# A change to a kernel

A Trainium2 kernel in Tile. Each change is traced through the code before it is run; then its result is given, and at the end why.

## The inputs

From the reference program:

~~~python
D_MODEL = 1024
BATCH = 1
SEQ = 1024
DEPTH = 1
ATT_HEADS = 8
ATT_KV_HEADS = 2
ATT_HEAD_DIM = 64
ATT_GROUP = ATT_HEADS // ATT_KV_HEADS
WINDOW = 128
ATT_BLOCK = 128
RET_HEADS = 4
RET_KEY_DIM = 128
RET_VAL_DIM = 256
RET_CHUNK = 128
D_FF = -(-8 * D_MODEL // (3 * 256)) * 256
EPS = 1e-6
ATT_Q_W = ATT_HEADS * ATT_HEAD_DIM
ATT_KV_W = ATT_KV_HEADS * ATT_HEAD_DIM
RET_QK_W = RET_HEADS * RET_KEY_DIM
RET_V_W = RET_HEADS * RET_VAL_DIM
IN_WIDTHS = (ATT_Q_W, ATT_KV_W, ATT_KV_W, RET_QK_W, RET_QK_W, RET_V_W, RET_V_W, D_MODEL, D_MODEL)
D_IN = sum(IN_WIDTHS)
kernel_name = "hybrid_swa_sink_alibi_retention_gated_swiglu"
_drawn_inputs = setup_inputs
def setup_inputs(seed: int = 0) -> dict:
    key = jax.random.key(seed)
    ks = jax.random.split(key, 16)
    f32 = jnp.float32
    def w(k, shape, fan_in):
        return jax.random.normal(k, shape, f32) * (fan_in ** -0.5)
    return {
        "x": jax.random.normal(ks[0], (BATCH, SEQ, D_MODEL), f32),
        "norm_mix": 1.0 + 0.02 * jax.random.normal(ks[1], (DEPTH, D_MODEL), f32),
        "w_in": w(ks[2], (DEPTH, D_MODEL, D_IN), D_MODEL),
        "att_sinks": 0.5 * jax.random.normal(ks[3], (DEPTH, ATT_HEADS), f32),
        "ret_gn_gain": 1.0 + 0.02 * jax.random.normal(ks[4], (DEPTH, RET_V_W), f32),
        "w_att_o": w(ks[5], (DEPTH, ATT_Q_W, D_MODEL), ATT_Q_W),
        "w_ret_o": w(ks[6], (DEPTH, RET_V_W, D_MODEL), RET_V_W),
        "w_out": w(ks[7], (DEPTH, D_MODEL, D_MODEL), D_MODEL),
        "norm_ffn": 1.0 + 0.02 * jax.random.normal(ks[8], (DEPTH, D_MODEL), f32),
        "w_gate": w(ks[9], (DEPTH, D_MODEL, D_FF), D_MODEL),
        "w_up": w(ks[10], (DEPTH, D_MODEL, D_FF), D_MODEL),
        "w_down": w(ks[11], (DEPTH, D_FF, D_MODEL), D_FF),
        "final_norm": 1.0 + 0.02 * jax.random.normal(ks[12], (D_MODEL,), f32),
    }
def setup_inputs(seed=0):
    import zlib
    import numpy as np
    out = dict(_drawn_inputs(seed))
    spreads = {}
    factors = {'norm_mix': 3.416,
     'att_sinks': 35.392,
     'ret_gn_gain': 8.0,
     'norm_ffn': 12.333,
     'final_norm': 8.352}
    for name, (base, spread) in spreads.items():
        noise = np.random.default_rng([zlib.crc32(name.encode()), seed]).standard_normal(out[name].shape)
        drawn = base * np.exp(spread * noise) if base else spread * noise
        out[name] = __import__('jax').numpy.asarray(drawn.astype(out[name].dtype))
    for name, factor in factors.items():
        out[name] = (out[name] * factor).astype(out[name].dtype)
    return out
~~~

## The kernel

This version passes the check below. Parts that the changes do not touch are left out, as marked.

~~~python
from contextlib import ExitStack
import numpy as np
import concourse.bass as bass
import concourse.tile as tile
from concourse import mybir
from concourse.masks import make_identity
from concourse._compat import with_exitstack
F32 = mybir.dt.float32
F32R = mybir.dt.float32r
AF = mybir.ActivationFunctionType
ALU = mybir.AluOpType
P = 128
S = 1024
D = 1024
FF = 2816
KD = D // P
NH = 2
HT = S // NH
NB = S // P
NF = FF // P
EPS = 1e-6
@with_exitstack
def trunk(ctx, tc, xT, gmix, gffn, ggn, gfin, sinks, w_in, w_rv, w_att_o, w_ret_o, w_out,
          w_gate, w_up, w_down, c_bias, c_bias0, c_mask, c_mT, c_dt, c_dq, c_dk, outT):
# ... lines 25 to 27 left out
    const = ctx.enter_context(tc.tile_pool(name="const", bufs=1))
    sm = ctx.enter_context(tc.tile_pool(name="sm", bufs=3))
    up = ctx.enter_context(tc.tile_pool(name="up", bufs=NSLOT))
    wst = ExitStack()
    wp = wst.enter_context(tc.tile_pool(name="wp", bufs=4))
    dr = ctx.enter_context(tc.tile_pool(name="dr", bufs=1, space=bass.MemoryType.DRAM))
    pj = ctx.enter_context(tc.tile_pool(name="pj", bufs=4, space=bass.MemoryType.PSUM))
    pa = ctx.enter_context(tc.tile_pool(name="pa", bufs=4, space=bass.MemoryType.PSUM))
    def ut(name, dt=F32):
        return up.tile([P, HT], dt, tag="u", name=name)
    def bank(name):
        return pj.tile([P, 512], F32, tag="pj", name=name)
    def abank(name):
        return pa.tile([P, 512], F32, tag="pa", name=name)
    def cload(src, name, pool=None, dt=F32):
        t = (pool or const).tile(list(src.shape), dt, name=name)
        nc.gpsimd.dma_start(t, src)
        return t
    gmix_s = const.tile([P, KD], F32, name="gmix_s")
    nc.scalar.dma_start(gmix_s, gmix)
    ident = const.tile([P, P], F32, name="ident")
    make_identity(nc, ident)
    ones = const.tile([P, 1], F32, name="ones")
    nc.gpsimd.memset(ones, 1.0)
    mhalf = const.tile([P, 4], F32, name="mhalf")
    nc.gpsimd.memset(mhalf, -0.5)
    d_m1 = dr.tile([KD, NH, P, HT], F32, name="d_m1")
# ... lines 55 to 61 stand in the diff
        nc.scalar.copy(out=hi, in_=raw)
        low(lo, raw, hi, eng)
    def wpart(w, a, b=1024, eng=None):
        hi, lo, raw, src = w
        c = slice(a, min(b, src.shape[1]))
        nc.sync.dma_start(raw[:, c], src[:, c])
        split(raw[:, c], hi[:, c], lo[:, c], eng)
    def wload(src, name, defer=False):
        if len(src.shape) == 3:
            src = src.rearrange("p k c -> p (k c)")
        n = src.shape[1]
        raw = wp.tile([P, 1024], F32, tag="raw", name=name + "_r", bufs=2)
        hi = wp.tile([P, 1024], F32R, tag="whi", name=name + "_h")
        lo = wp.tile([P, 1024], F32R, tag="wlo", name=name + "_l")
        w = hi, lo, raw, src
        if not defer:
            wpart(w, 0)
        return w
    def mm3(ps, wh, wl, xh, xl, start, stop):
        nc.tensor.matmul(ps, lhsT=wh, rhs=xh, start=start, stop=False)
        nc.tensor.matmul(ps, lhsT=wh, rhs=xl, start=False, stop=False)
        nc.tensor.matmul(ps, lhsT=wl, rhs=xh, start=False, stop=stop)
    def proj_half(w, X, half, nk, name):
        wh, wl = w[:2]
        ps = bank(name)
        for k in range(nk):
            c = slice(k * P, (k + 1) * P)
            xh, xl = X[k][half]
            mm3(ps, wh[:, c], wl[:, c], xh, xl, k == 0, k == nk - 1)
        return ps
    def gained(src, g, name):
        hi = ut(name + "_h", F32R)
        lo = ut(name + "_l", F32R)
        nc.scalar.activation(hi, src, AF.Copy, scale=g)
        nc.vector.scalar_tensor_tensor(out=lo, in0=src, scalar=g, in1=hi.bitcast(F32), op0=ALU.mult, op1=ALU.subtract)
        return hi, lo
    def square_acc(acc, src, first, name):
        if first:
            nc.scalar.activation(acc, src, AF.Square)
        else:
# ... lines 102 to 114 stand in the diff
        nc.gpsimd.tensor_tensor(out=r, in0=r, in1=mhalf[:, :nb], op=ALU.pow)
        return r
    def rstd_bcast(r, n, name, bank=bank):
        nb = n // P
        psb = bank(name + "_b")
        for t in range(nb):
            nc.tensor.matmul(psb[:, t * P:(t + 1) * P], lhsT=r[:, t:t + 1].broadcast_to([P, P]), rhs=ident,
                             start=True, stop=True)
        return psb[:, :n]
    xv = xT.rearrange("(k p) (h c) -> k h p c", p=P, h=NH)
    ov = outT.rearrange("(k p) c -> k p c", p=P)
    wz = const.tile([P, 256], mybir.dt.bfloat16, name="wz")
    nc.vector.memset(wz, 0.0)
    pw = abank("warm")
    for a in range(18):
        nc.tensor.matmul(pw[:, :256], lhsT=wz[:, :P], rhs=wz, start=True, stop=True)
    hT = [[None, None] for _ in range(KD)]
    bc1 = [wp.tile([P, HT], F32, name=f"bc1{a}", bufs=1) for a in range(NH)]
    rn = const.tile([P, NB], F32, name="rn")
    wk = wload(w_in[U_AK], "wak", defer=True)
    wv = wload(w_in[U_AV], "wav", defer=True)
    wpart(wk, 0, 256)
    xs = [[None, None] for _ in range(KD)]
    lastx = [None]
    def xload(k, half):
        t = ut(f"x{k}{half}")
        lastx[0] = nc.sync.dma_start(t, xv[k, half])
        xs[k][half] = t
        hT[k][half] = gained(t, gmix_s[:, k:k + 1], f"z{k}{half}")
    def kv_step(ps, w, k, half):
        c = slice(k * P, (k + 1) * P)
        xh, xl = hT[k][half]
        mm3(ps, w[0][:, c], w[1][:, c], xh, xl, k == 0, k == KD - 1)
    W = {}
    pk_, pv_, accs = [], [], []
    region = ExitStack()
    region.enter_context(tc.manual_schedule(engines={mybir.EngineType.SP}))
    for half in range(NH):
        pk_.append(bank(f"ak_p{half}"))
        pv_.append(abank(f"av_p{half}"))
        for k in range(KD):
# ... lines 156 to 166 left out
            else:
                kv_step(pv_[half], wv, k, half)
                if k == 5:
                    rr = [rstd_sum([accs[0]], HT, "rs10", rn[:, 0:4], abank)]
# ... lines 171 to 173 left out
        if half == 1:
            after = ExitStack()
            after.enter_context(tc.issue_after(getattr(lastx[0], "ins", lastx[0])))
            W["q", 0] = wload(w_in[U_AQ], "waq0")
            region.close()
        acc = ut(f"ssq{half}")
# ... lines 180 to 184 left out
    gfin_s = cload(gfin, "gfin_s")
    sink_s = cload(sinks, "sink_s")
    dk_s = cload(c_dk, "dk_s")
    def times_rstd(out, ps, half, scale=None):
# ... lines 189 to 193 left out
    def store(dst, t):
        nc.scalar.dma_start(dst, t)
# ... lines 196 to 203 left out
    with tc.tile_pool(name="kp", bufs=1) as kp:
# ... lines 205 to 262 left out
        def s1(i, half, n2):
# ... lines 264 to 268 left out
            for m in range(2):
# ... lines 270 to 272 left out
                lo = P if n == 0 else 0
# ... lines 274 to 293 left out
            js = slice(4 * n2, 4 * n2 + 4)
# ... lines 295 to 313 left out
        def s2(i, half, n2):
            pt = abank(f"pt{i}{half}{n2}")
            for c in range(4):
                cs = slice(c * P, (c + 1) * P)
                nc.tensor.transpose(pt[:, cs], U[i, half][2][n2][:, cs], ident)
            pair = []
            for d in range(2):
# ... lines 321 to 324 left out
                hi = ut(f"pmh{i}{half}{n2}{d}", F32R)
                lo = ut(f"pml{i}{half}{n2}{d}", F32R)
# ... lines 327 to 329 left out
        def s3(i, half, n2):
            if n2 == 0:
                att[i][half] = ut(f"ath{i}{half}", F32R), ut(f"atl{i}{half}", F32R)
            ah, al = att[i][half]
            po = abank(f"po{i}{half}{n2}")
            for m in range(2):
# ... lines 336 to 338 left out
                for d in ds_:
                    b = n - d
                    bs = slice((b % 4) * P, (b % 4 + 1) * P)
# ... lines 342 to 345 left out
            cs = slice(n2 * 256, (n2 + 1) * 256)
# ... lines 347 to 396 left out
        for half in range(NH):
# ... lines 398 to 405 left out
    RT = {}
# ... lines 407 to 411 left out
        ps = proj_half(W["r" + which, h], hT, half, KD, f"r{which}_p{h}{half}")
# ... lines 413 to 415 left out
    def rv_chunk(h, c2):
        if c2 == 0:
            W["rv", h] = [wload(w_rv[h, s], f"wrv{h}{s}") for s in range(2)]
        ps = bank(f"rv_p{h}{c2}")
        vh = ut(f"rvh{h}{c2}", F32R)
        vl = ut(f"rvl{h}{c2}", F32R)
        for cc in range(2):
            t = 2 * c2 + cc
            oc = slice(cc * 256, (cc + 1) * 256)
            tt = slice((t % 4) * P, (t % 4 + 1) * P)
            for kk in range(KD):
                wh, wl = W["rv", h][kk // 4][:2]
                c = slice((kk % 4) * 256, (kk % 4 + 1) * 256)
                xh, xl = hT[kk][t // 4]
# ... lines 430 to 439 left out
    def r1(h, half):
        qT, kT = RT["q", h, half], RT["k", h, half]
        pk = abank(f"pk{h}{half}")
        ps = abank(f"rs{h}{half}")
        for c in range(4):
            cs = slice(c * P, (c + 1) * P)
            nc.tensor.transpose(pk[:, cs], kT[:, cs], ident)
        for c in range(4):
            cs = slice(c * P, (c + 1) * P)
# ... lines 449 to 452 left out
        hl = ut(f"sTh{h}{half}", F32R), ut(f"sTl{h}{half}", F32R)
# ... lines 454 to 457 left out
        hl = ut(f"qdh{h}{half}", F32R), ut(f"qdl{h}{half}", F32R)
        split(qd, *hl)
        RT["qd", h, half] = hl
    def vch(h, c):
        vh, vl = RT["v", h, c // 2]
        cs = slice((c % 2) * 256, (c % 2 + 1) * 256)
        return vh[:, cs], vl[:, cs]
    def r2a(h, half):
        kh, kl = RT["kn", h, half]
        for c2 in range(2):
            pst = abank(f"rst{h}{half}{c2}")
            cs_ = [c for c in (4 * half + 2 * c2, 4 * half + 2 * c2 + 1) if c < NB - 1]
            for c in cs_:
                cs = slice((c % 4) * P, (c % 4 + 1) * P)
# ... lines 472 to 484 left out
    def r2b(h, half):
        sh, sl = RT["s", h, half]
        qh, ql = RT["qd", h, half]
        ys = []
        for c2 in range(2):
# ... lines 490 to 492 left out
            for cc in range(2):
                c = 4 * half + 2 * c2 + cc
                cs = slice((c % 4) * P, (c % 4 + 1) * P)
# ... lines 496 to 514 left out
    def r3(h, half):
        ys = RT["y", h, half]
# ... lines 517 to 525 left out
    def rg_chunk(b, half):
        if half == 0:
            W["rg", b] = wload(w_in[U_RG + b], f"wrg{b}")
        ps = proj_half(W["rg", b], hT, half, KD, f"rg_p{b}{half}")
        on = ut(f"onr{b}{half}")
# ... lines 531 to 534 left out
        nc.vector.tensor_tensor(out=s, in0=s, in1=on, op=ALU.mult)
        hl = ut(f"reh{b}{half}", F32R), ut(f"rel{b}{half}", F32R)
        split(s, *hl)
        ret[b][half] = hl
    def proj_chunks(h):
        c = [lambda w=w, hf=hf: rqk_chunk(h, hf, w) for w in ("q", "k") for hf in range(NH)]
# ... lines 541 to 543 left out
    rest = [lambda b=b, hf=hf: rg_chunk(b, hf) for b in range(KD) for hf in range(NH)]
    for h in range(4):
# ... lines 546 to 549 left out
        for half in range(NH):
            r1(h, half)
            fl.pop(0)()
            r2a(h, half)
            fl.pop(0)()
            r2b(h, half)
            fl.pop(0)()
            if h == 3:
                fl.pop(0)()
            r3(h, half)
            if h < 3:
                fl.pop(0)()
    for f in rest[8:]:
        f()
    mT = [[None, None] for _ in range(KD)]
    for b in range(KD):
        w = wload(w_ret_o[b], f"wro{b}")
        for half in range(NH):
# ... lines 568 to 573 left out
            nc.vector.tensor_tensor(out=sg, in0=ps, in1=sg, op=ALU.mult)
            nc.vector.tensor_tensor(out=m1, in0=m1, in1=sg, op=ALU.add)
            hl = ut(f"mh{b}{half}", F32R), ut(f"ml{b}{half}", F32R)
            split(m1, *hl)
            mT[b][half] = hl
    gf_ = gffn_s
    hn = [[None, None] for _ in range(KD)]
    bc2 = [ut(f"bc2{half}") for half in range(NH)]
    accs2 = []
    x2t = [[None, None] for _ in range(KD)]
    WO = {}
    def wo_x(b, half):
        t = ut(f"x2{b}{half}")
        nc.sync.dma_start(t, xv[b, half])
        x2t[b][half] = t
    def wo_w(b, half):
        r = fraw(w_out[b].rearrange("p k c -> p (k c)"), f"wout{b}{half}_r")
        WO[b, half] = [fsplit(r[:, c:c + 512], f"wout{b}{half}{c}") for c in (0, 512)]
    def wo_mm(b, half):
        ps = bank(f"wo_p{b}{half}")
        for k in range(KD):
            wh, wl = WO[b, half][k // 4]
# ... lines 596 to 601 stand in the diff
        nc.vector.tensor_tensor(out=t, in0=WO.pop((b, half)), in1=t, op=ALU.add)
        store(d_x2[b, half], t)
        if b == 0:
            accs2.append([ut(f"ssq2{half}")])
        if b < KD - 2:
            square_acc(accs2[half][0], t, b == 0, f"sq2{b}{half}")
        else:
            accs2[half].append(ut(f"sq2{b}{half}"))
            nc.scalar.activation(accs2[half][-1], t, AF.Square)
    def normed(b, half):
        t = x2t[b][half]
        nc.vector.scalar_tensor_tensor(out=t, in0=t, scalar=gf_[:, b:b + 1], in1=bc2[half],
                                       op0=ALU.mult, op1=ALU.mult)
        hn[b][half] = t
    def bc2_store(half, r):
        nc.scalar.copy(out=bc2[half], in_=rstd_bcast(r, HT, f"rs2{half}"))
    NJ = KD // 2
    X7 = {q: [None] * NJ for q in ("b11", "b21", "b22", "t1", "t2", "t3", "t4")}
    def xhi(q, j, t):
        hl = ut(f"X{q}{j}h", F32R), ut(f"X{q}{j}l", F32R)
        nc.scalar.copy(out=hl[0], in_=t)
        X7[q][j] = hl
    def xlo(q, j, t):
        low(X7[q][j][1], t, X7[q][j][0])
    wst.close()
    fst = ExitStack()
    fr = fst.enter_context(tc.tile_pool(name="fr", bufs=1, reuse_waits="tile"))
    fw = fst.enter_context(tc.tile_pool(name="fw", bufs=1, reuse_waits="tile"))
    def fraw(src, name):
        t = fr.tile([P, 1024], F32, tag="fraw", name=name, bufs=4)
        nc.sync.dma_start(t, src)
        return t
    def fsplit(src, name):
        hi = fw.tile([P, 512], F32R, tag="fwh", name=name + "_h", bufs=10)
        lo = fw.tile([P, 512], F32R, tag="fwl", name=name + "_l", bufs=10)
        split(src, hi, lo)
        return hi, lo
    def fsum(a, b, name):
        t = fr.tile([P, 512], F32, tag="fsum", name=name, bufs=4)
        nc.vector.tensor_tensor(out=t, in0=a, in1=b, op=ALU.add)
        return t
    E = mybir.EngineType
    manual = ExitStack()
    manual.enter_context(tc.manual_schedule(engines={E.DVE, E.Activation, E.Pool, E.SP}))
    steps, at = [], {}
    def ahead(k, f):
        at.setdefault(max(k, 0), []).append(f)
    for half in range(NH):
        for b in range(KD):
            k = len(steps)
            ahead(k - 3, lambda b=b, half=half: wo_x(b, half))
# ... lines 653 to 671 stand in the diff
        def raw(self, key):
            c = slice(0, 1024) if key[:2] == "ra" else slice(1024, 2048)
            self.s[key] = fraw(self.src[:, c], f"{self.name}_{key}")
        def cut(self, key, src):
            self.s[key] = fsplit(src, f"{self.name}_{key}")
        def add(self, key, a, b):
            self.s[key] = fsum(a, b, f"{self.name}_{key}")
        def done(self, r, c, t):
            if self.gate:
                s = ut(f"fs{self.p}{r}{c}") if (r, c) == (0, 0) else t
                nc.scalar.activation(s, t, AF.Silu)
                SIL[self.p, r, c] = s
# ... lines 684 to 690 stand in the diff
            b = {2: 1, 3: 5}.get(k, k)
            if get:
# ... lines 693 to 699 stand in the diff
            if k == 1:
                s["p1"] = ut(n + "_p1")
                nc.scalar.copy(out=s["p1"], in_=s["b", 1])
            elif k == 2:
                self.done(0, 0, s["b", 1])
            elif k == 6:
                s["n"] = ut(n + "_n")
                tt(out=s["n"], in0=s["b", 6], in1=s["p1"], op=ALU.subtract)
            elif k == 7:
                s["m"] = ut(n + "_m")
                tt(out=s["m"], in0=s["n"], in1=s["b", 7], op=ALU.add)
            else:
                r, c = {5: (1, 1), 4: (1, 0), 3: (0, 1)}[k]
                t = ut(f"{n}_c{k}")
                if k == 5:
                    tt(out=t, in0=s["m"], in1=s["b", 5], op=ALU.subtract)
                elif k == 4:
                    tt(out=t, in0=s["m"], in1=s["b", 4], op=ALU.add)
                else:
                    tt(out=t, in0=s["b", 5], in1=s["n"], op=ALU.subtract)
                self.done(r, c, t)
        def prep(self, k, rb):
            s = self.s
            if k == 1:
                self.cut("a11", s[rb][:, A11])
            elif k == 2:
                self.cut("a12", s[rb][:, A12])
            elif k == 6:
                self.cut("w2", s["s2"])
            elif k == 7:
                self.cut("w3", s["s3"])
            elif k == 5:
                self.cut("w1", s["s1"])
            elif k == 4:
# ... lines 734 to 736 left out
        def sums(self, k, rb):
            s = self.s
            if k == 1:
                self.add("s1", s["ra"][:, A21], s["ra"][:, A22])
            elif k == 2:
                self.add("s2", s["s1"], s[rb][:, A11])
            elif k == 3:
                self.add("s3", s["ra"][:, A21], s[rb][:, A11])
            else:
                self.add("s4", s["s2"], s[rb][:, A12])
    units = [Unit(w[p], f"f{k}{p}", p, k == "g") for p in range(NF // 2) for w, k in ((w_gate, "g"), (w_up, "u"))]
    NFILL, LEAD = 8, 6
    fsteps = []
    for i in range(NFILL):
        fsteps.append((units[i], 1))
        if i > 0:
            fsteps.append((units[i - 1], 2))
    fsteps.append((units[NFILL - 1], 2))
    for i, u in enumerate(units):
        fsteps += [(u, k) for k in ((6, 7, 5, 4, 3) if i < NFILL else (1, 6, 2, 7, 5, 4, 3))]
    for k, (u, q) in enumerate(fsteps, NWO):
        steps.append((lambda u=u, q=q: u.mm(q), lambda u=u, q=q: u.evac(q)))
        full = u not in units[:NFILL]
        rb = "rb" if full else "rc"
        if q == 1:
            ahead(k - LEAD - 3, lambda u=u: u.raw("rb"))
            if full:
                ahead(k - LEAD - 2, lambda u=u: u.raw("ra"))
                for d, i in ((1, 1), (0, 2), (-1, 3), (-3, 4)):
                    ahead(k - LEAD - d, lambda u=u, i=i: u.sums(i, "rb"))
        if q == 6 and not full:
            ahead(k - LEAD - 4, lambda u=u: u.raw("ra"))
            ahead(k - LEAD - 3, lambda u=u: u.raw("rc"))
            for d, i in ((2, 1), (1, 2), (0, 3), (-2, 4)):
                ahead(k - LEAD - d, lambda u=u, i=i: u.sums(i, "rc"))
        ahead(k - LEAD, lambda u=u, q=q, rb=rb: u.prep(q, "rb" if q in (1, 2) else rb))
    class Items:
        def __init__(self):
            self.l, self.due, self.i = [], [], 0
        def add(self, f):
            self.l.append(f)
        def split(self, q, j, t, d=2):
            n = len(self.l)
            self.due += [(n + d - 1, lambda: xhi(q, j, t())), (n + d + 1, lambda: xlo(q, j, t()))]
        def take(self, n):
            for _ in range(n):
                for f in [f for i, f in self.due if i <= self.i]:
                    f()
                self.due = [(i, f) for i, f in self.due if i > self.i]
                if self.l:
                    self.l.pop(0)()
# ... lines 788 to 792 left out
    for b in range(KD):
        late0.add(lambda b=b: normed(b, 0))
        late0.split("b21" if b % 2 else "b11", b // 2, lambda b=b: hn[b][0])
    T = [[[None] for _ in range(5)] for _ in range(NJ)]
    for j in range(NJ):
        e0, o0, e1, o1 = [lambda j=j, d=d, h=h: hn[2 * j + d][h] for h in range(NH) for d in range(2)]
        t1, t2, t3, t4 = [lambda j=j, i=i: T[j][i][0] for i in range(1, 5)]
        late1.add(lambda j=j: normed(2 * j, 1))
        late1.add(lambda j=j: normed(2 * j + 1, 1))
        late1.add(lambda j=j, a=e0, b=e1: tt2(T[j][1], None, a, b, ALU.subtract))
        late1.add(lambda j=j, a=o1, b=t1: tt2(T[j][2], f"t2_{j}", a, b, ALU.add))
        late1.split("t2", j, t2)
    for j in range(NJ):
        e0, o0, e1, o1 = [lambda j=j, d=d, h=h: hn[2 * j + d][h] for h in range(NH) for d in range(2)]
        t1, t2, t3, t4 = [lambda j=j, i=i: T[j][i][0] for i in range(1, 5)]
        late1.add(lambda j=j, a=e1, b=o1: tt2(T[j][3], None, a, b, ALU.subtract))
        late1.split("t3", j, t3)
        late1.split("t1", j, t1, 3)
    for j in range(NJ):
        e0, o0, e1, o1 = [lambda j=j, d=d, h=h: hn[2 * j + d][h] for h in range(NH) for d in range(2)]
        t1, t2, t3, t4 = [lambda j=j, i=i: T[j][i][0] for i in range(1, 5)]
# ... lines 814 to 960 stand in the diff
    dist = np.where(j <= i, i - j, i + P - j)
    bias = np.zeros((4, P, 2, P), np.float32)
    bias0 = np.zeros((4, P, 2, P), np.float32)
    for a in range(4):
        for g in range(2):
            slope = 2.0 ** -(4 * g + a + 1)
            bias[a, :, g] = -slope * dist
            bias0[a, :, g] = np.where(j <= i, -slope * dist, -1e30)
    mask = np.broadcast_to((j > i)[:, None, :], (P, 2, P)).astype(np.int32)
    mT = np.stack([(j >= i), (j < i)], 1).astype(np.float32)
    dt = np.zeros((P, 4, P), np.float32)
    dq = np.zeros((P, 4, P), np.float32)
# ... lines 973 to 981 left out
def _units(w, cols):
    k = w.shape[0] // P
    n = w.shape[1] // cols
    return w.reshape(k, P, n, cols).transpose(2, 1, 0, 3)
def _quads(w):
    k, n = w.shape[0] // (2 * P), w.shape[1] // (2 * P)
    q = w.reshape(k, 2, P, n, 2, P).transpose(3, 2, 4, 1, 0, 5)[:, :, ::-1]
    return q.reshape(n, P, 4 * k * P)
def _half_units(w, cols):
    u = _units(w, cols)
    n, _, k, _ = u.shape
    return u.reshape(n, P, 2, k // 2, cols).transpose(0, 2, 1, 3, 4)
def _layout(i):
    f = {k: np.asarray(v) for k, v in i.items()}
    W = f["w_in"][0]
# ... lines 997 to 999 left out
    win = np.concatenate([_units(m, P) for m in (ak, av, aq[:, perm], gr, ga, rq, rk, rg)])
    bias, bias0, mask, mT, dt, dq, dk = _consts()
    col = lambda v: v.reshape(-1, P).T
    return {
        "xT": f["x"].reshape(S, D).T,
        "gmix": col(f["norm_mix"][0]),
        "gffn": col(f["norm_ffn"][0]),
        "ggn": col(f["ret_gn_gain"][0]),
        "gfin": col(f["final_norm"]),
        "sinks": np.broadcast_to(f["att_sinks"], (P, 8)),
        "w_in": win,
        "w_rv": _half_units(rv, 256),
        "w_att_o": _units(f["w_att_o"][0][perm], P),
        "w_ret_o": _units(f["w_ret_o"][0], P),
# ... lines 1014 to 1020 stand in the diff
    import concourse.bacc as bacc
    from concourse.bass_utils import run_bass_kernel_spmd
    nc = bacc.Bacc("TRN2", target_bir_lowering=False, num_devices=1)
    arrays, args = {}, []
    for name, a in _layout(inputs).items():
        a = np.ascontiguousarray(a)
        arrays[f"in_{name}_dram"] = a
        args.append(nc.dram_tensor(f"in_{name}_dram", a.shape, mybir.dt.from_np(a.dtype), kind="ExternalInput").ap())
    out = nc.dram_tensor("out_0_dram", (D, S), F32, kind="ExternalOutput").ap()
    with tile.TileContext(nc) as tc:
        with tc.manual_schedule(engines={mybir.EngineType.PE}):
            trunk(tc, *args, out)
    r = run_bass_kernel_spmd(nc, [arrays], core_ids=[0])
    return np.ascontiguousarray(r.results[0]["out_0_dram"].T).reshape(1, S, D)
~~~

## The check

Each version is built for the chip and then run in the instruction-level simulator with its race detector on. The run must end, and the outputs must be finite and agree with the reference within bounds. A version can fail by a data race, a semaphore race, a deadlock, NaN or inf, wrong values, a read of memory that it has not written, or a refusal by the build. The simulator fills memory that was never written with NaN and refuses most reads of bytes that still belong to an earlier tile. Tile gives a tile its slot at its first write; tiles of one tag take their slots in the order in which the code first writes them, while other ready work may be reordered; a deadlock over slots is found when the kernel is built.

## Change 1, to the kernel above

~~~diff
--- before.py
+++ after.py
@@ -55,7 +55,8 @@
     d_gr = dr.tile([KD, NH, P, HT], F32, name="d_gr")
     d_on = dr.tile([KD, NH, P, HT], F32, name="d_on")
     d_x2 = dr.tile([KD, NH, P, HT], F32, name="d_x2")
-    d_a = dr.tile([NF, NH, P, HT], F32, name="d_a")
+    d_X = dr.tile([7, NF // 2, P, HT], F32, name="d_X")
+    d_S = dr.tile([2, KD // 2, P, NF // 2 * P], F32, name="d_S")
     def low(out, raw, hi, eng=None):
         (eng or nc.vector).tensor_tensor(out=out, in0=raw, in1=hi.bitcast(F32), op=ALU.subtract)
     def split(raw, hi, lo, eng=None):
@@ -102,13 +103,22 @@
             sq = ut(name)[:, :src.shape[1]]
             nc.scalar.activation(sq, src, AF.Square)
             nc.gpsimd.tensor_tensor(out=acc, in0=acc, in1=sq, op=ALU.add)
+    between = []
+    def tick():
+        if between:
+            between.pop(0)()
+    def rstd_mms(accs, n, name, bank=bank):
+        pss = bank(name + "_s")
+        return pss, [lambda t=t, a=a, acc=acc: nc.tensor.matmul(
+            pss[:, t:t + 1], lhsT=acc[:, t * P:(t + 1) * P], rhs=ones, start=a == 0, stop=a == len(accs) - 1,
+            skip_group_check=True) for t in range(n // P) for a, acc in enumerate(accs)]
     def rstd_sum(accs, n, name, r=None, bank=bank):
+        pss, mms = rstd_mms(accs, n, name, bank)
+        for f in mms:
+            f()
+        return rstd_end(pss, n, name, r)
+    def rstd_end(pss, n, name, r=None):
         nb = n // P
-        pss = bank(name + "_s")
-        for t in range(nb):
-            for a, acc in enumerate(accs):
-                nc.tensor.matmul(pss[:, t:t + 1], lhsT=acc[:, t * P:(t + 1) * P], rhs=ones,
-                                 start=a == 0, stop=a == len(accs) - 1)
         if r is None:
             r = sm.tile([P, 4], F32, tag="rstd", name=name + "_r")[:, :nb]
         nc.vector.tensor_scalar(out=r, in0=pss[:, :nb], scalar1=1.0 / D, scalar2=EPS, op0=ALU.mult, op1=ALU.add)
@@ -596,6 +606,8 @@
             c = slice(k % 4 * P, (k % 4 + 1) * P)
             xh, xl = mT[k][half]
             mm3(ps, wh[:, c], wl[:, c], xh, xl, k == 0, k == KD - 1)
+            tick()
+            tick()
         WO[b, half] = ps
     def wo_evac(b, half):
         t = x2t[b][half]
@@ -653,19 +665,34 @@
             ahead(k - 2, lambda b=b, half=half: wo_w(b, half))
             steps.append((lambda b=b, half=half: wo_mm(b, half), lambda b=b, half=half: wo_evac(b, half)))
     NWO = len(steps)
-    def product(ps, w, q, start, stop):
-        for j in range(NJ):
-            xh, xl = X7[q][j]
+    def product(ps, w, xs, start, stop):
+        for j, (xh, xl) in enumerate(xs):
             c = slice(j * P, (j + 1) * P)
-            nc.tensor.matmul(ps, lhsT=w[0][:, c], rhs=xh, start=start and j == 0, stop=False,
-                             skip_group_check=True)
-            nc.tensor.matmul(ps, lhsT=w[0][:, c], rhs=xl, start=False, stop=False, skip_group_check=True)
-            nc.tensor.matmul(ps, lhsT=w[1][:, c], rhs=xh, start=False, stop=stop and j == NJ - 1,
-                             skip_group_check=True)
+            for i, (a, x) in enumerate(((0, xh), (0, xl), (1, xh))):
+                nc.tensor.matmul(ps, lhsT=w[a][:, c], rhs=x, start=start and j == 0 and i == 0,
+                                 stop=stop and j == len(xs) - 1 and i == 2, skip_group_check=True)
+                tick()
     A21, A22 = slice(0, 512), slice(512, 1024)
     A11, A12 = A21, A22
-    SIL = {}
+    SIL, AT = {}, {}
     held, now = [], [0]
+    QN = ["b11", "b21", "t2", "t3", "t4", "t1", "b22"]
+    def keep(q, p, t, d):
+        held.append((now[0] + d, lambda: store(d_X[QN.index(q), p], t)))
+    def token_sums(p, i):
+        if i == 0:
+            t1, t3 = ut(f"a1{p}"), AT[p, 0, 1]
+            nc.vector.tensor_tensor(out=t1, in0=AT[p, 0, 0], in1=t3, op=ALU.subtract)
+            nc.vector.tensor_tensor(out=t3, in0=t3, in1=AT[p, 1, 1], op=ALU.subtract)
+            AT[p, "t1"] = t1
+            keep("t1", p, t1, 2)
+            keep("t3", p, t3, 2)
+        else:
+            t2, t4 = ut(f"a2{p}"), AT[p, 1, 0]
+            nc.vector.tensor_tensor(out=t2, in0=AT[p, 1, 1], in1=AT[p, "t1"], op=ALU.add)
+            nc.vector.tensor_tensor(out=t4, in0=t4, in1=t2, op=ALU.subtract)
+            keep("t2", p, t2, 2)
+            keep("t4", p, t4, 2)
     class Unit:
         def __init__(self, src, name, p, gate):
             self.src, self.name, self.p, self.gate, self.s = src, name, p, gate, {}
@@ -684,7 +711,12 @@
             else:
                 s = SIL.pop((self.p, r, c))
                 nc.vector.tensor_tensor(out=s, in0=t, in1=s, op=ALU.mult)
-                held.append((now[0] + 3, lambda: store(d_a[2 * self.p + r, c], s)))
+                AT[self.p, r, c] = s
+                if (r, c) != (0, 1):
+                    keep({(0, 0): "b11", (1, 1): "b22", (1, 0): "b21"}[r, c], self.p, s, 3)
+                else:
+                    for i in range(2):
+                        held.append((now[0] + 1 + i, lambda i=i: token_sums(self.p, i)))
         def mm(self, k):
             s, n = self.s, self.name
             get = {1: bank, 6: abank, 7: abank, 5: bank, 4: abank}.get(k)
@@ -693,7 +725,7 @@
                 s["b", k] = get(f"{n}_{k}")
             w, q = {1: ("a11", "b11"), 2: ("a12", "b21"), 3: ("w4", "b22"), 4: ("a22", "t4"), 5: ("w1", "t1"),
                     6: ("w2", "t2"), 7: ("w3", "t3")}[k]
-            product(s["b", b], s[w], q, k not in (2, 3), True)
+            product(s["b", b], s[w], X7[q], k not in (2, 3), True)
         def evac(self, k):
             s, n = self.s, self.name
             tt = nc.vector.tensor_tensor
@@ -814,147 +846,231 @@
         late1.add(lambda j=j, a=o0, b=t2: tt2(T[j][4], None, a, b, ALU.subtract))
         late1.split("t4", j, t4)
         late1.split("b22", j, o1, 3)
-    r2 = [None, None]
+    NG, NM = NF // 2, KD // 2
+    PIECES = [range(0, 4), range(4, 8), range(8, 11)]
+    STAGES = list(zip((1, 2, 6, 7, 4, 5, 3), QN))
+    ND = len(steps)
+    XD = {q: [None] * NG for q in QN}
+    XR, DW, DB, SB = {}, {}, {}, {}
+    x2 = [[None, None] for _ in range(KD)]
+    blk = lambda i: slice(i * NG * P, (i + 1) * NG * P)
+    W21, W22, W11, W12 = [w_down[:, :, blk(i)] for i in range(4)]
+    def x_load(q, j):
+        if (q, j) == ("b11", NG - 1):
+            XR[q, j] = AT[j, 0, 0]
+            return
+        t = ut(f"r{q}{j}")
+        nc.sync.dma_start(t, d_X[QN.index(q), j])
+        XR[q, j] = t
+    def x_hi(q, j):
+        hl = ut(f"D{q}{j}h", F32R), ut(f"D{q}{j}l", F32R)
+        nc.scalar.copy(out=hl[0], in_=XR[q, j])
+        XD[q][j] = hl
+    def x_lo(q, j):
+        low(XD[q][j][1], XR.pop((q, j)), XD[q][j][0])
+    def dw_raw(k, m, pc):
+        js = PIECES[pc]
+        n = len(js) * P
+        c = slice(js[0] * P, js[0] * P + n)
+        a = fr.tile([P, 1024], F32, tag="fraw", name=f"dr{k}{m}{pc}", bufs=4)
+        src = {1: [W11], 2: [W12], 6: [W21, W22], 7: [W21, W11], 4: [W22], 5: [d_S[0]], 3: [d_S[1], W12]}[k]
+        for i, w in enumerate(src):
+            nc.sync.dma_start(a[:, i * 512:i * 512 + n], w[m, :, c])
+        r = [a[:, i * 512:i * 512 + n] for i in range(len(src))]
+        if k == 6:
+            b = fr.tile([P, 1024], F32, tag="fraw", name=f"ds{k}{m}{pc}", bufs=4)
+            nc.sync.dma_start(b[:, :n], W11[m, :, c])
+            r.append(b[:, :n])
+        DW[k, m, pc] = r
+    def dw_sum(k, m, pc):
+        r = DW[k, m, pc]
+        c = slice(PIECES[pc][0] * P, (PIECES[pc][-1] + 1) * P)
+        for i in range(1, len(r)):
+            t = fr.tile([P, 512], F32, tag="fsum", name=f"dt{k}{m}{pc}{i}", bufs=4)[:, :len(PIECES[pc]) * P]
+            nc.vector.tensor_tensor(out=t, in0=r[0], in1=r[i], op=ALU.add)
+            r[0] = t
+            if k == 6:
+                held.append((now[0] + 2, lambda i=i, t=t: store(d_S[i - 1, m, :, c], t)))
+    def dw_cut(k, m, pc):
+        r = DW.pop((k, m, pc))[0]
+        n = len(PIECES[pc]) * P
+        hi = fw.tile([P, 512], F32R, tag="fwh", name=f"dwh{k}{m}{pc}", bufs=10)[:, :n]
+        lo = fw.tile([P, 512], F32R, tag="fwl", name=f"dwl{k}{m}{pc}", bufs=10)[:, :n]
+        split(r, hi, lo)
+        SB[k, m, pc] = hi, lo
+    def d_mm(k, q, m, pc, cs):
+        b = {2: 1, 3: 5}.get(k, k)
+        if pc == 0 and k not in (2, 3):
+            DB[b, m] = (bank if b in (1, 5) else abank)(f"d{b}_{m}")
+        xs_ = [(h[:, cs], l[:, cs]) for h, l in (XD[q][j] for j in PIECES[pc])]
+        product(DB[b, m][:, cs], SB[k, m, pc], xs_, pc == 0 and k not in (2, 3), pc == 2)
+    def x2load(b, half):
+        t = ut(f"y{b}{half}")
+        nc.sync.dma_start(t, d_x2[b, half])
+        x2[b][half] = t
+    N_, acc3 = {}, [None, None]
+    def d_square(t, half):
+        if acc3[half] is None:
+            acc3[half] = ut(f"ssq3{half}")
+            square_acc(acc3[half], t, True, "")
+        else:
+            square_acc(acc3[half], t, False, f"sq3{half}")
+    def d_evac(k, m, cs):
+        tt = nc.vector.tensor_tensor
+        ps = DB[{2: 1, 3: 5}.get(k, k), m]
+        x11, x12, x21, x22 = x2[2 * m][0], x2[2 * m][1], x2[2 * m + 1][0], x2[2 * m + 1][1]
+        if k == 1:
+            N_[m] = ut(f"dn{m}")
+            nc.scalar.copy(out=N_[m], in_=ps)
+        elif k == 2:
+            tt(out=x11, in0=ps, in1=x11, op=ALU.add)
+            d_square(x11, 0)
+        elif k == 6:
+            tt(out=N_[m], in0=ps, in1=N_[m], op=ALU.subtract)
+            tt(out=x12, in0=x12, in1=N_[m], op=ALU.subtract)
+        elif k == 7:
+            tt(out=N_[m], in0=ps, in1=N_[m], op=ALU.add)
+            tt(out=x21, in0=x21, in1=N_[m], op=ALU.add)
+            tt(out=x22, in0=x22, in1=N_[m], op=ALU.add)
+        elif k == 4:
+            tt(out=x21, in0=ps, in1=x21, op=ALU.add)
+            d_square(x21, 0)
+        elif k == 5:
+            tt(out=x22, in0=x22, in1=ps, op=ALU.subtract)
+            d_square(x22, 1)
+        else:
+            tt(out=x12[:, cs], in0=ps[:, cs], in1=x12[:, cs], op=ALU.add)
+            if cs == FULL:
+                d_square(x12, 1)
+            else:
+                sq = ut(f"sq3l{m}{cs.start}")[:, :256]
+                nc.scalar.activation(sq, x12[:, cs], AF.Square)
+                sq3.setdefault(cs.start, []).append(sq)
+    FULL, LOW, HIGH = slice(0, HT), slice(0, 256), slice(256, HT)
+    sq3 = {}
+    for si, (k, q) in enumerate(STAGES):
+        runs = [(m, FULL) for m in range(NM)]
+        if k == 3:
+            runs = [(0, FULL), (1, FULL), (2, LOW), (3, LOW), (2, HIGH), (3, HIGH)]
+        for ri, (m, cs) in enumerate(runs):
+            for pc in range(3):
+                t = len(steps)
+                i = 3 * ri + pc
+                if cs != HIGH:
+                    ahead(t - LEAD - (3 if k == 6 else 2), lambda a=(k, m, pc): dw_raw(*a))
+                    ahead(t - LEAD - 1, lambda a=(k, m, pc): dw_sum(*a))
+                    ahead(t - LEAD, lambda a=(k, m, pc): dw_cut(*a))
+                if si + 1 < len(STAGES) and i < NG:
+                    nq = STAGES[si + 1][1]
+                    ahead(t - 2, lambda a=(nq, i): x_load(*a))
+                    ahead(t, lambda a=(nq, i): x_hi(*a))
+                    ahead(t + 1, lambda a=(nq, i): x_lo(*a))
+                if pc == 0:
+                    for b, half in {2: [(0, 0)], 6: [(0, 1)], 7: [(1, 0), (1, 1)]}.get(k, []):
+                        ahead(t - 1, lambda b=2 * m + b, half=half: x2load(b, half))
+                steps.append((lambda a=(k, q, m, pc, cs): d_mm(*a),
+                              (lambda a=(k, m, cs): d_evac(*a)) if pc == 2 else lambda: None))
+    for j in range(NG):
+        ahead(ND - 6 + j // 3, lambda j=j: x_load("b11", j))
+        ahead(ND - 5 + j // 3, lambda j=j: x_hi("b11", j))
+        ahead(ND - 4 + j // 3, lambda j=j: x_lo("b11", j))
+    def finish(psb, half, cs, bs, post=held):
+        n = cs.stop - cs.start
+        o = ut(f"o{bs[0]}{half}{cs.start}").rearrange("p (b c) -> p b c", c=n)
+        for d, b in enumerate(bs):
+            nc.vector.scalar_tensor_tensor(out=o[:, d], in0=x2[b][half][:, cs], scalar=gfin_s[:, b:b + 1],
+                                           in1=psb, op0=ALU.mult, op1=ALU.mult)
+        f = lambda: out_dma(nc.sync, o, half, cs, bs)
+        if post is None:
+            f()
+        else:
+            post.append((now[0] + 1, f))
+    def out_dma(eng, o, half, cs, bs):
+        step = bs[1] - bs[0] if len(bs) > 1 else 1
+        c0 = half * HT + cs.start
+        eng.dma_start(ov[bs[0]:bs[-1] + 1:step, :, c0:c0 + cs.stop - cs.start].rearrange("b p c -> p b c"), o[:, :len(bs)])
+    pre, post = {}, {}
+    def stats(k, accs, n, name, use, bank=bank, gap=1):
+        box = []
+        def q():
+            box.append(rstd_mms(accs(), n, name, bank))
+            between.extend(box[0][1])
+        def e():
+            while between:
+                tick()
+            box.append(rstd_end(box[0][0], n, name))
+        pre.setdefault(k, []).append(q)
+        post.setdefault(k, []).append(e)
+        post.setdefault(k + gap, []).append(lambda: use(box[1]))
+    stats(KD + 1, lambda: accs2[0], HT, "rs20", lambda r: bc2_store(0, r))
+    stats(NWO + 1, lambda: accs2[1], HT, "rs21", lambda r: bc2_store(1, r))
+    fin = []
+    def fin_half0(r):
+        psb = rstd_bcast(r, HT, "rs30", abank)
+        fin.extend([lambda b=b: finish(psb, 0, FULL, [b]) for b in range(KD)])
+    def fin_low(r):
+        psb = rstd_bcast(r, 256, "rs31", abank)
+        fin.extend([lambda b=b: finish(psb, 1, LOW, [b, b + 2]) for b in (0, 1, 4, 5)])
+    NL = len(steps)
+    K4 = ND + 5 * 12
+    stats(K4 + 3, lambda: [acc3[0]], HT, "rs30", fin_half0, abank)
+    stats(NL - 5, lambda: [acc3[1][:, LOW]] + sq3[0], 256, "rs31", fin_low, abank)
     for k, (mm, evac) in enumerate(steps):
         now[0] = k
         for f in at.get(k, []):
             f()
+        for f in pre.get(k, []):
+            f()
         mm()
         evac()
-        if k == KD + 1:
-            r2[0] = rstd_sum(accs2[0], HT, "rs20")
-        if k == KD + 2:
-            bc2_store(0, r2[0])
+        for f in post.get(k, []):
+            f()
         if k >= KD + 2:
             late0.take(3)
-        if k == NWO + 1:
-            r2[1] = rstd_sum(accs2[1], HT, "rs21")
-        if k == NWO + 2:
-            bc2_store(1, r2[1])
         if k >= NWO + 2:
             late1.take(3)
-        while held and (held[0][0] <= k or k == len(steps) - 1):
-            held.pop(0)[1]()
+        if fin and (k >= NL - 4 or k % 2):
+            fin.pop(0)()
+        due = [f for d, f in held if d <= k]
+        held[:] = [(d, f) for d, f in held if d > k]
+        for f in due:
+            f()
+    n = 256
+    ys = {}
+    for b in (3, 5, 7):
+        y = ut(f"fy{b}")[:, :n]
+        nc.scalar.activation(y, x2[b][1][:, HIGH], AF.Copy, scale=gfin_s[:, b:b + 1])
+        ys[b] = y
+    nb = n // P
+    sqs = [acc3[1][:, HIGH]] + sq3[256]
+    pss = [abank(f"rs3l{t}") for t in range(nb)]
+    r = sm.tile([P, 4], F32, tag="rstd", name="rs3l_r")[:, :nb]
+    for a, acc in enumerate(sqs):
+        for t in range(nb):
+            nc.tensor.matmul(pss[t][:, :1], lhsT=acc[:, t * P:(t + 1) * P], rhs=ones,
+                             start=a == 0, stop=a == len(sqs) - 1)
+    for t in range(nb):
+        nc.vector.tensor_scalar(out=r[:, t:t + 1], in0=pss[t][:, :1], scalar1=1.0 / D, scalar2=EPS,
+                                op0=ALU.mult, op1=ALU.add)
+    nc.gpsimd.tensor_tensor(out=r, in0=r, in1=mhalf[:, :nb], op=ALU.pow)
+    for f in fin:
+        f()
+    for _, f in held:
+        f()
+    psb = rstd_bcast(r, n, "rs3l", abank)
+    rb = ut("rb3")[:, :n]
+    nc.scalar.copy(out=rb, in_=psb)
+    finish(psb, 1, HIGH, [0, 2], None)
+    finish(psb, 1, HIGH, [4, 6], None)
+    finish(psb, 1, HIGH, [1], None)
+    for bs in ([3], [5, 7]):
+        o = ut(f"o3l{bs[0]}").rearrange("p (b c) -> p b c", b=2)
+        for d, b in enumerate(bs):
+            nc.gpsimd.tensor_tensor(out=o[:, d], in0=ys[b], in1=rb, op=ALU.mult)
+        out_dma(nc.scalar, o, 1, HIGH, bs)
     manual.close()
     fst.close()
-    ar = ctx.enter_context(tc.tile_pool(name="ar", bufs=8, reuse_waits="tile"))
-    wp = ctx.enter_context(tc.tile_pool(name="wp2", bufs=4, reuse_waits="tile"))
-    x2 = [[None, None] for _ in range(KD)]
-    def x2load(b, half):
-        t = ut(f"y{b}{half}")
-        nc.sync.dma_start(t, d_x2[b, half])
-        x2[b][half] = t
-    def aload(f, halves=range(NH)):
-        res = []
-        for half in halves:
-            t = ar.tile([P, HT], F32, tag="ar", name=f"ar{f}{half}", bufs=8)
-            nc.sync.dma_start(t, d_a[f, half])
-            hl = ut(f"fah{f}{half}", F32R), ut(f"fal{f}{half}", F32R)
-            split(t, *hl)
-            res.append(hl)
-        return res
-    def down(n_, w, aT, b, c0, n, name):
-        half = c0 // HT
-        cs = slice(c0 % HT, c0 % HT + n)
-        ps = abank(f"d_p{name}{b}{c0}")[:, :n]
-        for j in range(n_):
-            ah, al = aT[j][half]
-            wh, wl = w(j)
-            mm3(ps, wh, wl, ah[:, cs], al[:, cs], j == 0, j == n_ - 1)
-        t = x2[b][half][:, cs]
-        nc.vector.tensor_tensor(out=t, in0=ps, in1=t, op=ALU.add)
-        return t
-    def finish(psb, c0, n, b0, nb, dma=None):
-        half = c0 // HT
-        cs = slice(c0 % HT, c0 % HT + n)
-        o = ut(f"o{b0}{c0}").rearrange("p (b c) -> p b c", c=n)
-        for d in range(nb):
-            nc.vector.scalar_tensor_tensor(out=o[:, d], in0=x2[b0 + d][half][:, cs], scalar=gfin_s[:, b0 + d:b0 + d + 1],
-                                           in1=psb, op0=ALU.mult, op1=ALU.mult)
-        nc.sync.dma_start(ov[b0:b0 + nb, :, c0:c0 + n].rearrange("b p c -> p b c"), o[:, :nb])
-    f0 = 0
-    for size in GROUPS:
-        fs = list(range(f0, f0 + size))
-        f0 += size
-        if f0 == size:
-            aT = [aload(f, (0,)) + [None] for f in fs]
-            for half in range(NH):
-                for b in range(KD):
-                    w = wload(w_down[b, :, fs[0]:fs[-1] + 1, :], f"wd{f0}{b}{half}")
-                    x2load(b, half)
-                    down(size, lambda j: [x[:, j * P:(j + 1) * P] for x in w[:2]], aT, b, half * HT, HT, str(f0))
-                    if half == 0 and b < size:
-                        aT[b][1] = aload(fs[b], (1,))[0]
-            continue
-        aT = [aload(f) for f in fs]
-        if fs[-1] < NF - 1:
-            for b in range(KD):
-                w = wload(w_down[b, :, fs[0]:fs[-1] + 1, :], f"wd{f0}{b}")
-                for half in range(NH):
-                    down(size, lambda j: [x[:, j * P:(j + 1) * P] for x in w[:2]], aT, b, half * HT, HT, str(f0))
-            continue
-        wd = []
-        for f in fs:
-            raw, hi, lo = [wp.tile([P, 1024], F32 if g == "raw" else F32R, tag=g, name=f"wl{f}{g}", bufs=2 if g == "raw" else 4)
-                           for g in ("raw", "whi", "wlo")]
-            nc.sync.dma_start(raw.rearrange("p (b c) -> p b c", c=P), w_down[:, :, f, :].rearrange("b p c -> p b c"))
-            split(raw, hi, lo)
-            wd.append((hi, lo))
-        pend, late = None, []
-        for c0, n in ((0, HT), (HT, 256), (HT + 256, 256)):
-            acc = ut(f"ssq3{c0}")[:, :n]
-            sqs = [acc]
-            for b in range(KD):
-                t = down(size, lambda j: [x[:, b * P:(b + 1) * P] for x in wd[j][:2]], aT, b, c0, n, str(f0))
-                if b < KD - 2:
-                    square_acc(acc, t, b == 0, f"sq3{b}{c0}")
-                else:
-                    sq = ut(f"sq3{b}{c0}")[:, :n]
-                    nc.scalar.activation(sq, t, AF.Square)
-                    sqs.append(sq)
-                if pend and b == 3:
-                    pr = rstd_sum(pend[0], pend[2], f"rs3{pend[1]}")
-                if pend and b == 5:
-                    psb = rstd_bcast(pr, pend[2], f"rs3{pend[1]}")
-                    w = min(HT // pend[2], 2)
-                    late += [(psb, pend[1], pend[2], bb, w) for bb in range(0, KD, w)]
-                if late and b < KD - 1:
-                    finish(*late.pop(0))
-                    if late and n == HT:
-                        finish(*late.pop(0))
-            pend = sqs, c0, n
-        c0 = HT + 256
-        ys = []
-        for b in (5, 6, 7):
-            y = ut(f"fy{b}")[:, :n]
-            nc.scalar.activation(y, x2[b][NH - 1][:, HT - n:], AF.Copy, scale=gfin_s[:, b:b + 1])
-            ys.append(y)
-        nb = n // P
-        pss = [bank(f"rs3l{t}") for t in range(nb)]
-        r = sm.tile([P, 4], F32, tag="rstd", name="rs3l_r")[:, :nb]
-        for a, acc in enumerate(sqs):
-            for t in range(nb):
-                nc.tensor.matmul(pss[t][:, :1], lhsT=acc[:, t * P:(t + 1) * P], rhs=ones,
-                                 start=a == 0, stop=a == len(sqs) - 1)
-        for t in range(nb):
-            nc.vector.tensor_scalar(out=r[:, t:t + 1], in0=pss[t][:, :1], scalar1=1.0 / D, scalar2=EPS,
-                                    op0=ALU.mult, op1=ALU.add)
-        nc.gpsimd.tensor_tensor(out=r, in0=r, in1=mhalf[:, :nb], op=ALU.pow)
-        while late:
-            finish(*late.pop(0))
-        psb = rstd_bcast(r, n, f"rs3{c0}")
-        rb = ut("rb3")[:, :n]
-        nc.scalar.copy(out=rb, in_=psb)
-        finish(psb, c0, n, 0, 2)
-        finish(psb, c0, n, 2, 2)
-        finish(psb, c0, n, 4, 1)
-        for b0, w in ((5, 1), (6, 2)):
-            o = ut(f"o3l{b0}").rearrange("p (b c) -> p b c", b=2)
-            for d in range(w):
-                nc.gpsimd.tensor_tensor(out=o[:, d], in0=ys[b0 - 5 + d], in1=rb, op=ALU.mult)
-            nc.scalar.dma_start(ov[b0:b0 + w, :, c0:c0 + n].rearrange("b p c -> p b c"), o[:, :w])
 NSLOT = 70
-GROUPS = [7, 6, 6, 3]
 def _consts():
     i = np.arange(P)[:, None]
     j = np.arange(P)[None, :]
@@ -1014,7 +1130,7 @@
         "w_out": _units(f["w_out"][0], P),
         "w_gate": _quads(f["w_gate"][0]),
         "w_up": _quads(f["w_up"][0]),
-        "w_down": _units(f["w_down"][0], P),
+        "w_down": _quads(f["w_down"][0]),
         "c_bias": bias, "c_bias0": bias0, "c_mask": mask, "c_mT": mT, "c_dt": dt, "c_dq": dq, "c_dk": dk,
     }
 def kernel(**inputs):
~~~

### Trace

1. Hunks in order.
   - Scratch: `d_a` is replaced by DRAM `d_X` and `d_S`.
   - Statistics: `rstd_sum` is split into `rstd_mms` and `rstd_end`. The list `between` and `tick()` place those matmuls between others.
   - `wo_mm`: two `tick()` calls per k.
   - `product`: takes a list of operands and calls `tick()`.
   - `AT`, `keep`, `token_sums`: form sums of the activations and store them in `d_X`.
   - `Unit.done`: keeps its results in `AT`.
   - `Unit.mm`: passes `X7[q]`.
   - Tail: the grouped down projection becomes a seven-product scheme of 6 × 12 + 18 steps. It uses tags `fraw` (4 slots), `fsum` (4), `fwh`/`fwl` (10 each), `u` (70) and PSUM `pj`/`pa`, all under the manual schedule of DVE, Activation, Pool and SP.
   - Layout: `w_down` goes through `_quads`.

2. Layout. For `w_down` (2816 × 1024), `_quads` has k = 11 and n = 4, so its shape is (4, 128, 5632). `blk(i)` covers 11 · 128 = 1408 columns, and 4 · 1408 = 5632. `PIECES` are 4, 4 and 3 blocks: 512, 512 and 384 columns. The shapes agree.

3. Statistics matmuls. Does interleaving break accumulation? `rstd_mms` lists t outer and accumulator inner. Each group therefore starts after the previous column of its bank has finished, and the interleaved matmuls write another tile's bank. As the Trainium skill states for PSUM, `first_mm` clears bits and not data, so finished columns keep their sums. `e()` drains `between` before reading. This closes.

4. Activation sums. Is a tile altered before it is stored? Let the last unit start at K, so its order 1, 6, 2, 7, 5, 4, 3 occupies K..K+6 and ND = K+7.
   - `b21` comes from k = 4 at K+5 and its store is due at K+8.
   - `token_sums(p, 1)`, which overwrites that tile, is due at (K+6)+2 = K+8. It comes later in `held`, so the store is issued first and the write is ordered behind that read as a tile dependency.
   - `AT[10, 0, 0]` is set at K+2 = ND-5, and `x_load("b11", 10)` runs at ND-6+3 = ND-3.
   - `b21` for p = 10 is stored at ND+1 and loaded at ND+8 (i = 10, t-2).

   Every name is written before it is read.

5. Weight cuts, `fwh`/`fwl`. A piece is cut at t-6 and used at t, so seven are live. In stage 3, pieces for m = 2 and 3 serve LOW and then HIGH, six in all, and HIGH cuts nothing new. Ten slots hold them.

6. Raw tiles, `fraw`. For k = 6, two tiles are loaded at t-9 and read at t-7. Single raws are loaded at t-8 and read at t-6. Where stage 2 meets stage 6, five tiles can be wanted against four slots. Can that stall become a cycle? The fifth load waits on SP for a cut one step later. That cut needs a raw already issued on SP, and the x loads queued behind serve a later step. It is a stall only.

7. Sum tiles, `fsum`: `fr.tile([P, 512], F32, tag="fsum", ..., bufs=4)`. For k = 6, `r` has three entries, so `for i in range(1, len(r))` makes two tiles per piece. Both are also stored late: `held.append((now[0] + 2, lambda i=i, t=t: store(d_S[i - 1, m, :, c], t)))`. `store` is `nc.scalar.dma_start`, on Activation's queue.
   Stage order is 1, 2, 6, ..., so k = 6 covers t = ND+24 to ND+35. Its sums run at t-7, from ND+17 on:
   - ND+17: A1, A2, stores due at the end of ND+19.
   - ND+18: B1, B2, stores due at the end of ND+20. Four slots are now full.
   - ND+19: C1, C2 need A's slots.
   - ND+20: D1, D2 need B's slots, because C's stores are due only at ND+21.

   Each of C and D is written within `for f in at.get(k, [])`, at the start of its step. The stores that free its slots are issued by `for f in due` at the end of that same step. The question is whether Activation can reach those stores while DVE waits.

8. Step ND+19 by hand. It is stage 2, offset 7, pc = 1, so its evac is `lambda: None`. Activation's work ahead of A's stores is an `x_hi` copy and the cut's hi copy. Both precede the sum in `at`, and neither depends on C1. Activation issues A's stores, and DVE then writes C1 and C2. This step only delays.

9. Step ND+20 by hand. It is stage 2, offset 8, so m = 2, pc = 2, and `d_evac(2, 2, FULL)` runs. In code order:
   - DVE: `dw_sum` for t = ND+27 writes D1 and waits for a slot held by B1 or B2.
   - DVE, later: `tt(out=x11, in0=ps, in1=x11, op=ALU.add)`.
   - Activation: `d_square(x11, 0)` issues `activation(..., AF.Square)` on x11, which needs that `tt`.
   - Activation, later: the stores of B1 and B2 from `due`.

   D1 waits for B1's store. That store stands behind the Square on Activation, the Square waits for `tt`, and `tt` stands behind D1 on DVE.

10. Can an engine step around this? `manual.enter_context(tc.manual_schedule(engines={E.DVE, E.Activation, E.Pool, E.SP}))` is closed only after the tail, so both queues keep code order. The Trainium skill also gives the ScalarE and VectorE queues as strict FIFO. No fifth slot exists: B1, B2, C1 and C2 occupy all four, and C's stores come at ND+21. Nor does an early release exist, since B1 and B2 are each read by their own store. The cycle is closed on these two engines whatever the timing.

11. Do the earlier squares escape? At ND+14 no k = 6 sums are pending. At ND+17 the tiles A1 and A2 take slots that the units' sums have left, so the add and the square proceed. ND+20 is the first meeting.

12. Remaining places, briefly. The combination in `d_evac` is consistent with its stage order: N is formed at 6 and 7 and added before 4, 5 and 3. `d_S` is written in stage 6 and read for 5 and 3 much later. The last statistics use separate banks per column. The lines that define some late helpers are left out; they do not touch `fsum`.

13. Weighing. The one certain fault is the slot cycle of step 9, which holds on every schedule that the fixed orders allow. Slots are resolved at build time, so it should surface there as a deadlock, before any value is computed. The doubt left is how strictly the manual schedule keeps a DMA issue on Activation's queue in code order. The forecast is a deadlock.

Verdict before the run: it deadlocks (chance of passing: 13 in 100).

### Result

The version deadlocked.

~~~text
DeadlockException: Deadlock detected!
Tile fg2_ra_8248 (needed by I-8249, InstDMACopy from kernel.py::644) is waiting for a slot of tag 'fraw' of pool 'fr' (bufs=4); all of that tag's slots are held by fg1_ra_8029, fg1_rc_8052, fu1_ra_8139, fu1_rc_8162.
Tile fg0_c4_8111 (needed by I-8112, InstTensorTensor from kernel.py::749) is waiting for a slot of tag 'u' of pool 'up' (bufs=70); all of that tag's slots are held by Xb110h_7328, Xb110l_7329, Xb111h_7383, Xb111l_7384, Xb112h_7441, Xb112l_7442, Xb113h_7451, Xb113l_7452, Xb210h_7378, Xb210l_7379, Xb211h_7388, Xb211l_7389, Xb212h_7446, Xb212l_7447, Xb213h_7499, Xb213l_7500, Xb220h_7870, Xb220l_7871, Xb221h_7899, Xb221l_7900, Xb222h_7907, Xb222l_7908, Xb223h_7915, Xb223l_7916, Xt10h_7814, Xt10l_7815, Xt11h_7822, Xt11l_7823, Xt12h_7852, Xt12l_7853, Xt13h_7861, Xt13l_7862, Xt20h_7679, Xt20l_7680, X [cut]
If the tiles on a line above must be live at the same time, raise bufs= for their tag or give some of them another tag.
  line 1146, in kernel: with tile.TileContext(nc) as tc:
~~~

## Trying a fix

The message puts DVE at `fg0_c4`, waiting on tag `u` (70 slots, list cut); the `fraw` wait is likely the weight loads queued behind. The `X7` pairs hold 7·4·2 = 56, leaving 14. With `NFILL` 8, at that write live are seven `p1` tiles, four `fs` tiles, and `n`, `m`, `c5` of `fg0`: 14, so `c4` is the fifteenth. `AT[self.p, r, c] = s` set it off: each `fs` formerly ended at its store, now it lasts until `token_sums`. A repair must hold fewer early tiles; 70 slots plus `fr` and `fw` already take 204 KiB. Six fill units peak at 13, in `fu0`. The `fsum` cycle of trace step 9 is real too and lies later: stores one step sooner leave at most four tiles.

~~~diff
--- before.py
+++ after.py
@@ -778,5 +778,5 @@
                 self.add("s4", s["s2"], s[rb][:, A12])
     units = [Unit(w[p], f"f{k}{p}", p, k == "g") for p in range(NF // 2) for w, k in ((w_gate, "g"), (w_up, "u"))]
-    NFILL, LEAD = 8, 6
+    NFILL, LEAD = 6, 6
     fsteps = []
     for i in range(NFILL):
@@ -891,5 +891,5 @@
             r[0] = t
             if k == 6:
-                held.append((now[0] + 2, lambda i=i, t=t: store(d_S[i - 1, m, :, c], t)))
+                held.append((now[0] + 1, lambda i=i, t=t: store(d_S[i - 1, m, :, c], t)))
     def dw_cut(k, m, pc):
         r = DW.pop((k, m, pc))[0]
~~~

Six `p1` and three `fs` tiles leave room for `fg0_c4`, and `fu0` peaks at 13 of 14. The first product 6 moves to NWO+12; the late splits should end at NWO+11, though part of `Items` is left out. In the tail `u` stays near 63, and each pair of `fsum` stores is issued before the pair that reuses its slots. The fifth `fraw` load waits only for a cut one step on. Left-out lines and values remain the risk; a pass is likely. Chance of passing: 82 in 100.

The patched version passed the check.

The pass, in the simulator and not on a chip, confirms the two edits together; neither was run alone, so the `fsum` edit is not proven by itself. The patch cures both slot cycles and gives up two early fill units, nothing of the change. "A repair must hold fewer early tiles" is too strong: a larger `NSLOT`, paid for by slots of another tag that are not needed, would also do. Step 5 of the trace counts seven of the ten `fwh`/`fwl` slots in use in the tail; whether the unit phase can spare any rests on left-out lines. The end at NWO+11 rests on left-out lines.

## Why change 1 failed

A slot comes back only after the last use of its tile, and in manually ordered queues a write that waits for a slot also holds back everything behind it. If every use that would free a slot stands behind the waiting write, in its own queue or through the others, the build deadlocks; if one such use can still run, the write only waits. In straight code like this kernel's, a peak of live tiles, counted in code order, that fits the slots of the tag is safe. A peak above them has to be traced in this way. Before the change each activation tile went to `d_a` and was released, so the early units left only their `_p1` tiles behind.

The same rule holds for `fsum`: a store that frees a slot has to be issued before the waiting write can block that store's queue.

On a chip. The build stops while the instructions are being ordered, so no program exists and nothing reaches a chip.

The trace in hindsight. The forecast was right, but by a wrong cause for this run: steps 7 to 11 follow tag `fsum`, while the message names `u` and `fraw` in the unit phase, earlier. No step summed `u`, whose 70 slots step 1 lists.

Step 13 is false where it says "The one certain fault is the slot cycle of step 9". The `u` cycle is also certain and is met first.

The `fsum` numbers recount correctly, and that second cycle follows from the printed order. No run showed it: the failing build reports the earlier cycle, and the patched version mends both at once. Step 6 called the `fraw` shortage at the stage boundary a stall only; the patched version keeps that order and was built and passed.

To carry over. When a change keeps a tile for a later use instead of storing it and letting it go, count every live tile of its tag at each first write, including operands read again later such as `s["m"]`, before tracing any smaller tag.
